# A change to a kernel

A Trainium2 kernel in Tile. Each change is traced through the code before it is run; then its result is given, and at the end why.

## The inputs

From the reference program:

~~~python
D_MODEL = 1024
BATCH = 1
SEQ = 2048
DEPTH = 1
DEC_BATCH = 8
DEC_SEQ = 4
PAST_LEN = 8192
PAGE_SIZE = 128
HEAD_DIM = 64
N_HEADS = 8
N_KV_HEADS = 2
GROUP = N_HEADS // N_KV_HEADS
ATTN_DIM = N_HEADS * HEAD_DIM
KV_DIM = N_KV_HEADS * HEAD_DIM
WINDOW = 128
BLOCK = WINDOW
ROPE_THETA = 500000.0
ROPE_DIM = HEAD_DIM // 4
CONV_DIM = D_MODEL // 2
CONV_WIDTH = 31
FFN_DIM = -(-8 * D_MODEL // (3 * 256)) * 256
RMS_EPS = 1e-6
LN_EPS = 1e-5
NEG_INF = -1e30
IN_SIZES = (ATTN_DIM, KV_DIM, KV_DIM, CONV_DIM, CONV_DIM, D_MODEL, D_MODEL)
IN_COLS = sum(IN_SIZES)
IN_SPLITS = tuple(int(s) for s in np.cumsum(IN_SIZES)[:-1])
kernel_name = "hybrid_conformer_conv_swa_sink_decoder_step"
_first_inputs = setup_inputs
_narrow_inputs = setup_inputs
~~~

The reference program's inputs, by name, type and shape:

~~~text
x_prompt: float32 [1, 2048, 1024]
x_sample: float32 [8, 4, 1024]
state_k_win: float32 [1, 8, 128, 2, 64]
state_v_win: float32 [1, 8, 128, 2, 64]
state_conv: float32 [1, 8, 30, 512]
c_prompt: float32 [1, 1024]
c_sample: float32 [8, 1024]
norm1_g: float32 [1, 1024]
norm2_g: float32 [1, 1024]
w_ada: float32 [1, 1024, 6144]
b_ada: float32 [1, 6144]
w_in: float32 [1, 1024, 3840]
sinks: float32 [1, 8]
w_attn_o: float32 [1, 512, 1024]
conv_w: float32 [1, 31, 512]
conv_b: float32 [1, 512]
conv_ln_g: float32 [1, 512]
conv_ln_b: float32 [1, 512]
w_conv_o: float32 [1, 512, 1024]
w_out: float32 [1, 1024, 1024]
w_ffn_in: float32 [1, 1024, 5632]
w_ffn_out: float32 [1, 2816, 1024]
final_norm_g: float32 [1024]
~~~

## The kernel

This version passes the check below. Parts that the changes do not touch are left out, as marked.

~~~python
from functools import partial
from contextlib import ExitStack
import numpy as np
import concourse.bass as bass
import concourse.tile as tile
from concourse import mybir
from concourse._compat import with_exitstack
F32 = mybir.dt.float32
F32R = mybir.dt.float32r
AF = mybir.ActivationFunctionType
ALU = mybir.AluOpType
AX = mybir.AxisListType
D = 1024
# ... lines 14 to 23 left out
KD = D // 128
# ... lines 25 to 30 left out
GROUPS = [
    dict(t0=0, w=1024, chunks=[(0, 512), (512, 512)], out=[(0, 336), (336, 336), (672, 352)]),
    dict(t0=1024, w=1056, chunks=[(0, 352), (352, 352), (704, 352)], out=[(0, 352), (352, 352), (704, 352)]),
]
PASSES = [
# ... lines 36 to 105 left out
class Builder:
    def __init__(self, ctx, tc, a, o):
# ... lines 108 to 110 left out
        P = bass.MemoryType.PSUM
        self.big = ctx.enter_context(tc.tile_pool(name="big", bufs=30))
        self.tmpp = ctx.enter_context(tc.tile_pool(name="tmpp", bufs=11))
        self.wrp = ctx.enter_context(tc.tile_pool(name="wrp", bufs=2))
# ... lines 115 to 117 left out
        self.pmm = ctx.enter_context(tc.tile_pool(name="pmm", bufs=4, space=P))
        self.pss = ctx.enter_context(tc.tile_pool(name="pss", bufs=2, space=P))
        self.ptt = ctx.enter_context(tc.tile_pool(name="ptt", bufs=2, space=P))
        self.xT_d = [[self.dram(f"xT{g}_{f}", (128, GROUPS[g]["w"])) for f in range(KD)] for g in range(2)]
        self.x2_d = {(g, c): self.dram(f"x2s{g}{c}", (KD, 128, 352)) for g, c in ((0, 2), (1, 1), (1, 2))}
        self.gate_d = [[self.dram(f"gate{g}_{m}", (128, GROUPS[g]["w"])) for m in range(16)] for g in range(2)]
        self.tasks = []
        self.soon = []
        self.task_t = 0.0
        self.task_dt = 4200
# ... lines 128 to 131 left out
        self.room = self.banks = 0
# ... lines 133 to 135 left out
    def slot(self, name, w=SLOT, dt=F32):
        return self.big.tile([128, w], dt, tag="s", name=name)
    def tmp(self, name, w=512, dt=F32):
        return self.tmpp.tile([128, w], dt, tag="tmp", name=name)
    def mm(self):
        return self.pmm.tile([128, 512], F32, tag="mm", name="mm")
    def ps(self):
        return self.pss.tile([128, 512], F32, tag="ps", name="ps")
    def pt(self):
        return self.ptt.tile([128, 512], F32, tag="pt", name="pt")
    def bank(self):
        self.banks += 1
        return self.mm() if self.banks % 3 else self.pt()
    def add_unit(self, key, fill):
        self.plan.append((key, fill, None))
    def add_parts(self, keys, fills):
        st = {}
        for j, key in enumerate(keys):
            self.plan.append((key, fills[j] if j < len(fills) else None, (st, j)))
    def w_dma(self):
# ... lines 156 to 158 left out
        if fill is not None:
            if i < self.n_boot:
                raw = self.slot("wr0", 1024)
            else:
                src = self.raw_from(i)
                raw = self.slot("wr", 1024) if src == "slot" else self.wrp.tile([128, 1024], F32, tag="wr", name="wr")
                self.raw_live[src] += 1
                self.room -= src == "slot"
# ... lines 167 to 174 left out
    def raw_from(self, i):
        key, _, part = self.plan[i]
        if self.raw_live["wr"] < 2:
            return "wr"
        spare = self.raw_extra and self.room > 0 and not self.raw_live["slot"]
        return "slot" if spare and (part is not None or key[0] == "fo") else None
    def raw_free(self, i):
        src = self.raw_src.pop(i)
        self.raw_live[src] -= 1
        self.room += src == "slot"
# ... lines 185 to 201 left out
    def w_conv(self):
        i = len(self.units)
        raw = self.raws[i]
        key, _, part = self.plan[i]
# ... lines 206 to 267 left out
        live = set(self.pair_of[self.done:])
# ... lines 269 to 279 left out
    def w_done(self, n=1):
        self.done += n
        self.w_prefetch()
    def build_plan(self):
# ... lines 284 to 325 left out
        order = self.in_order(0)
        for q, keys in ((2, []), (0, order[:2]), (3, order[2:3]), (1, order[3:4])):
            for u in range(4):
                self.add_unit(("ada", q, u), ada(q, u))
            for key in keys:
                add_in(key)
        self.n_boot = len(self.plan)
        self.boot_ada = {i for i, (key, *_) in enumerate(self.plan) if key[0] == "ada"}
# ... lines 334 to 338 left out
        for g in range(2):
            for n, key in enumerate(self.in_order(g)):
# ... lines 341 to 373 left out
        for p in range(1, KF // 2 - 1):
            out += [("G1", 2 * p), ("G2", p - 1), ("G1", 2 * p + 1)]
        return out + [("G1", KF - 2), ("G1", KF - 1), ("G2", KF // 2 - 2), ("G2", KF // 2 - 1)]
    def step(self, gens, i=0):
        try:
            return next(gens[i])
        except StopIteration:
            gens.pop(i)
            return 1
    def pump(self, slack=1400, lag=3500):
        if self.tasks and self.T.t >= self.task_t:
            self.task_t = max(self.task_t, self.T.t - 3000) + self.task_dt
            self.step(self.tasks)
        self.V.t = max(self.V.t, self.T.t - lag)
        self.w_prefetch()
        i = 0
        while i < len(self.soon):
            if self.step(self.soon, i) is None:
                i += 1
        i = 0
        while i < len(self.bg) and self.V.t < self.T.t + slack:
            if self.step(self.bg, i) is None:
                i += 1
    def drain(self):
        while self.tasks or self.bg:
            if self.tasks:
                self.step(self.tasks)
            i = 0
            while i < len(self.bg):
                if self.step(self.bg, i) is None:
                    i += 1
        self.V.t = self.T.t
    def run(self, gen):
        for _ in gen:
            pass
    def gemm(self, ps, cw, terms, hi_first=False, mid=False):
        n = len(terms)
        mms = []
        for wh, wl, xh, xl in terms:
            mms += [(0, wh, xh), (1, wh, xl), (0, wl, xh)]
        if hi_first:
            mms.sort(key=lambda t: t[0])
        for i, (_, w, x) in enumerate(mms):
            self.T.matmul(ps[:, :cw], w, x, start=(i == 0), stop=(i == 3 * n - 1))
            if mid and i == 3 * n // 2 - 1:
                self.pump()
    def gemm_tile(self, unit, act, c0, cw, nk=8, mo=0, hi_first=False, mid=False):
        wh = unit[0].rearrange("p (k m) -> p k m", k=nk)
        wl = unit[1].rearrange("p (k m) -> p k m", k=nk)
        ps = self.mm()
        s = slice(mo * 128, mo * 128 + 128)
# ... lines 425 to 431 stand in the diff
        for n, (c0, cw) in enumerate(chunks):
# ... lines 433 to 439 stand in the diff
                    self.w_done()
    def sample_cols(self, g, c0, cw):
        if g == 1 and c0 + cw == GROUPS[1]["w"]:
            return cw - NS, True
        return cw, False
    def bview(self, ap):
        return ap.rearrange("p (b t) -> p b t", t=S_LEN)
    def bvec(self, m, f):
        return m[:, f, 1:9].unsqueeze(2).to_broadcast([128, NB_S, S_LEN])
    def params_load(self):
        nc, a = self.nc, self.a
        crow = self.crow = self.slot("crow", 1024)
        nc.sync.dma_start(out=crow[0:1], in_=a["c_prompt"])
        nc.sync.dma_start(out=crow[1:9], in_=a["c_sample"])
        self.ident = self.const.tile([128, 128], F32, name="ident")
        nc.sync.dma_start(out=self.ident, in_=a["ident"])
    def params(self):
        nc, c, crow = self.nc, self.const, self.crow
        self.crow = None
        self.ones = c.tile([128, 128], F32, name="ones")
        self.V.memset(self.ones, 1.0)
        self.mean_d = c.tile([128, 1], F32, name="mean_d")
        self.V.memset(self.mean_d, 1.0 / D)
        self.mean_c = c.tile([128, 1], F32, name="mean_c")
        self.V.memset(self.mean_c, 1.0 / CD)
        self.mhalf = c.tile([128, 1], F32, name="mhalf")
        self.V.memset(self.mhalf, -0.5)
        self.rv = c.tile([128, 6, 3], F32, name="rv")
        self.V.memset(self.rv, 1.0)
        self.uh = c.tile([128, KC, CW - 1], F32, name="uh")
        self.V.memset(self.uh, 0.0)
        ps = self.pt()
        for k in range(KD):
            self.T.transpose(ps[:, k * 9:k * 9 + 9], crow[:9, k * 128:k * 128 + 128], self.ident[:9, :9])
        cT = self.cT = c.tile([128, KD, 18], F32, name="cT")
        self.V.memset(cT, 0.0)
        nc.scalar.activation(out=cT[:, :, :9], in_=ps[:, :72].rearrange("p (k b) -> p k b", b=9), func=AF.Silu)
        self.cs2 = c.tile([128, KD, 18], F32R, name="cs2")
        self.V.tensor_copy(self.cs2[:, :, :9], cT[:, :, :9])
        self.V.tensor_tensor(out=self.cs2[:, :, 9:], in0=cT[:, :, :9], in1=self.cs2[:, :, :9].bitcast(F32), op=ALU.subtract)
        self.mods = {n: c.tile([128, KD, 9], F32, name=f"mod_{n}") for n in self.MODN}
    def vec_load(self):
        nc, a, c = self.nc, self.a, self.const
        rows = self.vrows = self.slot("vrows", 128)
        r0 = 0
        self.vec = c.tile([128, 76], F32, name="vec")
        self.voff = {}
        for name, n in VROWS:
            nc.sync.dma_start(out=rows[r0:r0 + n], in_=a[name].rearrange("o (n p) -> (o n) p", p=128))
            self.voff[name] = r0
            r0 += n
    def vec_turn(self):
        r0 = sum(n for _, n in VROWS)
        rows, self.vrows = self.vrows, None
        ps = self.pt()
        self.T.transpose(ps[:, :r0], rows[:r0, :], self.ident[:r0, :r0])
        self.V.tensor_copy(self.vec, ps[:, :r0])
    def params2(self):
        nc, a, c = self.nc, self.a, self.const
        self.cw = c.tile([128, KC, CW], F32, name="cw")
        wr = self.slot("cwr", CD)
        nc.sync.dma_start(out=wr[:CW], in_=a["conv_w"][0])
        ps = self.pt()
# ... lines 503 to 531 left out
    def ada_unit(self, q, u):
# ... lines 533 to 535 left out
        if u == 0:
            self.ada_flush()
            self.ada_ps = self.mm()
        ps = self.ada_ps
# ... lines 540 to 547 left out
        self.w_done()
# ... lines 549 to 553 left out
        def tail():
            pt = ps
            for i in range(4):
                self.T.transpose(pt[:, i * 18:i * 18 + 18], row[:18, i * 128:i * 128 + 128], self.ident[:18, :18])
            n, f0 = self.MODN[q // 2], (q % 2) * 4
            dst = self.mods[n][:, f0:f0 + 4]
            p3 = pt[:, :72].rearrange("p (f b) -> p f b", f=4)
# ... lines 561 to 583 left out
    def x_cols(self, g, c0, w):
        if c0 >= 1024:
            return self.a["x_sample"].rearrange("b t d -> (b t) d")[c0 - 1024:c0 - 1024 + w]
        t0 = GROUPS[g]["t0"] + c0
# ... lines 588 to 595 left out
    def x_block(self, g, c0, cw, tiles, ss, keep, squares=True, act=False):
        nc = self.nc
        nf = min(KD, 512 // cw)
        for n, f0 in enumerate(range(0, KD, nf)):
            ps = self.mm() if squares is None and n % 4 > 1 else self.pt()
# ... lines 601 to 618 left out
    def x_squares(self, tiles, ss, vector=False):
# ... lines 620 to 627 left out
    def x_spill(self, g, c0, cw, keep):
        for f in range(KD):
# ... lines 630 to 635 left out
    def x_second(self):
        ss = self.ss1
        blocks = [(i * 256, 256) for i in range(4)] + [(1024, NS)]
        tiles = self.x_load(1, *blocks[0])
        yield None
        for i, (c0, cw) in enumerate(blocks):
# ... lines 642 to 645 left out
    def diag(self, r, t0, toks):
        dg = self.tmp("dg")
        full = sum(1 for _, w in toks if w == 128)
# ... lines 649 to 658 left out
    def diag_bcast(self, dg, toks):
        ps = self.ps()
        full = sum(1 for _, w in toks if w == 128)
# ... lines 662 to 699 left out
    def h_chunk(self, g, keep, rb, c0, cw, fs=range(KD)):
# ... lines 701 to 715 left out
    def h_second(self):
        rbs = []
        self.x_order = [(f, c0, cw) for c0, cw in GROUPS[1]["chunks"] for f in range(KD)]
        self.xs = []
        self.x_fetch(0)
        for c0, cw in GROUPS[1]["chunks"]:
# ... lines 722 to 728 left out
        for i, (c0, cw) in enumerate(GROUPS[1]["chunks"]):
            for _ in range(2):
# ... lines 731 to 738 left out
        for i, (c0, cw) in enumerate(GROUPS[1]["chunks"]):
            yield from self.h_chunk(1, None, rbs[i], c0, cw)
            rbs[i] = None
            self.h_ready = c0 + cw
    def in_evac(self, key):
        nc = self.nc
        kind, g, i = key
        W = GROUPS[g]["w"]
        if kind == "gb":
            sg = self.sg = self.slot("sg")
            def evac(ps, c0, cw):
                nc.scalar.activation(out=sg[:, c0:c0 + cw], in_=ps[:, :cw], func=AF.Sigmoid)
        elif kind == "ga":
            sg = self.sg
            u = self.u[i] = self.slot(f"u{i}", CW - 1 + 1024)
            self.V.tensor_copy(u[:, :CW - 1], self.uh[:, i])
            def evac(ps, c0, cw):
                pw, smp = self.sample_cols(g, c0, cw)
                self.V.tensor_tensor(out=u[:, CW - 1 + c0:CW - 1 + c0 + pw], in0=ps[:, :pw], in1=sg[:, c0:c0 + pw], op=ALU.mult)
                if smp:
                    self.V.tensor_tensor(out=self.us[:, i], in0=ps[:, pw:cw], in1=sg[:, c0 + pw:c0 + cw], op=ALU.mult)
        elif kind in "kvq":
            if kind == "k":
                self.cs = [self.slot("cosT"), self.slot("sinT")]
                t0 = GROUPS[g]["t0"]
                for s in range(2):
                    nc.sync.dma_start(out=self.cs[s][:, :W], in_=self.a["cs"][s][:, t0:t0 + W])
                self.sw = [self.slot(f"sw{s}") for s in range(2)]
                for s in self.sw:
                    nc.gpsimd.memset(s, 0.0)
                if g == 1:
                    nc.scalar.activation(out=self.kg[:, :128], in_=self.kg[:, 1024:1152], func=AF.Copy)
                dst = self.kg[:, 128:128 + W]
            elif kind == "v":
                dst = self.vT = self.slot("vT")
            else:
                dst = self.slot(f"q{i}")
                self.q.append(dst)
            def evac(ps, c0, cw):
                nc.scalar.activation(out=dst[:, c0:c0 + cw], in_=ps[:, :cw], func=AF.Copy)
        else:
            def evac(ps, c0, cw):
                st = self.tmp("gst")
                nc.scalar.activation(out=st[:, :cw], in_=ps[:, :cw], func=AF.Copy)
                nc.scalar.dma_start(out=self.gate_d[g][i][:, c0:c0 + cw], in_=st[:, :cw])
        return evac
    def in_done(self, key):
        nc = self.nc
        kind, g, i = key
        W = GROUPS[g]["w"]
        if kind == "ga":
            self.u_ready[i] = True
            self.V.tensor_copy(self.uh[:, i], self.u[i][:, 1024:1024 + CW - 1])
            if i == 0:
                self.bg.append(self.conv_gen(g))
        elif kind == "k":
            self.rope(self.kg[:, 128:128 + W], self.sw[0], W)
        elif kind == "q":
            then = (lambda: self.tasks.append(self.attn_gen(g))) if i == 3 else None
            self.rope(self.q[i][:, :W], self.sw[(i + 1) % 2], W, then)
            if i == 3:
                self.cs = self.sw = None
    def mixer_in(self, g, skip=0):
        order = self.in_order(g)[skip:]
# ... lines 803 to 810 stand in the diff
        for key in order:
            if key[0] == "k":
                while self.tasks:
                    self.step(self.tasks)
                self.gf = None
                self.task_dt = 4200
            self.gemm_group([key], self.h, g, self.in_evac)
            self.in_done(key)
            if key == ("gate", g, 14):
                self.gate_start(g)
            self.ada_next()
        self.h = None
    def boot_state(self):
        self.q = []
        self.u = [None] * KC
        self.u_ready = [False] * KC
    def rope(self, x, sw, W, then=None):
        nc = self.nc
        cos, sin = self.cs
        for b in (0, 64):
            nc.scalar.dma_start(out=sw[b:b + 8, :W], in_=x[b + 8:b + 16])
            nc.scalar.dma_start(out=sw[b + 8:b + 16, :W], in_=x[b:b + 8])
        nc.gpsimd.tensor_tensor(out=sw[:80, :W], in0=sw[:80, :W], in1=sin[:80, :W], op=ALU.mult)
        def rest():
            yield None
            self.V.tensor_tensor(out=x[:80], in0=x[:80], in1=cos[:80, :W], op=ALU.mult)
            yield None
            self.V.tensor_tensor(out=x[:80], in0=x[:80], in1=sw[:80, :W], op=ALU.add)
            if then is not None:
                yield None
                then()
        self.soon.append(rest())
    def hist_raws(self):
        raws = [self.tmp("hraw") for _ in range(2)]
        for r in range(2):
            self.nc.sync.dma_start(out=raws[r][:120], in_=self.a["state_conv"][0, r * 4:r * 4 + 4].rearrange("b t c -> (b t) c"))
        return raws
    def hist_load(self, raws):
        hist = [self.slot(f"hist{i}", 2 * NB_S * 34).rearrange("p (i b t) -> p i b t", i=2, b=NB_S) for i in range(2)]
        def fill():
            for r in range(2):
                ps = self.pt()
                for i in range(KC):
                    self.T.transpose(ps[:, i * 120:i * 120 + 120], raws[r][:120, i * 128:i * 128 + 128], self.ident[:120, :120])
                for i in range(KC):
                    self.V.tensor_copy(hist[i // 2][:, i % 2, r * 4:r * 4 + 4, :CW - 1],
                                       ps[:, i * 120:i * 120 + 120].rearrange("p (b t) -> p b t", t=CW - 1))
                raws[r] = None
                yield None
            for i in range(KC):
                self.V.tensor_copy(hist[i // 2][:, i % 2, :, CW - 1:], self.bview(self.us[:, i]))
        return hist, fill()
    def conv_state_out(self):
        nc, o = self.nc, self.o
        ps = self.pt()
# ... lines 866 to 870 left out
        ps = self.pt()
# ... lines 872 to 878 left out
    def conv_gen(self, g):
        nc, G = self.nc, GROUPS[g]
        W, chunks = G["w"], G["chunks"]
# ... lines 882 to 894 left out
        waiting = list(range(KC))
# ... lines 896 to 935 left out
        for c0, cw in chunks:
# ... lines 937 to 950 left out
        for c0, cw in chunks:
# ... lines 952 to 965 left out
    def rstd_bcast(self, g, sm, c0, cw, ones, eps):
# ... lines 967 to 969 left out
        ps = self.ps()
# ... lines 971 to 973 left out
        for t, (c, w) in enumerate(toks):
            self.T.matmul(ps[:w, t:t + 1], sm[:, c:c + w], ones, start=True, stop=True)
        full = sum(1 for _, w in toks if w == 128)
# ... lines 977 to 990 left out
    def v_block(self, g, n, i):
        nc = self.nc
        ps = self.pt()
# ... lines 994 to 1002 left out
        src = self.kg[:, (n + 1) * 128:(n + 2) * 128]
        c0 = (bi + 1) % 2 * 128
# ... lines 1005 to 1017 left out
    def attn_scores(self, qs, kv, mask):
# ... lines 1019 to 1022 left out
        P = []
        for j in range(4):
            ps = self.ps() if j < 2 else self.mm()
# ... lines 1026 to 1028 left out
            for n, keys in enumerate((self.kh, self.kl)):
                self.T.matmul(ps[:, :256 + KPAD], qs[:, j], keys[:, kv], start=(n == 0), stop=(n == 1))
# ... lines 1031 to 1047 left out
    def attn_transpose(self, st):
        nc = self.nc
        out = []
        for s in range(2):
            ps = self.pt()
# ... lines 1053 to 1059 left out
    def attn_pv(self, bi, kv, pt, parts):
        nc = self.nc
        o = self.mm()
        for s, (hi, lo) in enumerate(pt):
# ... lines 1064 to 1069 left out
    def attn_gen(self, g):
        nc = self.nc
        if g == 1:
            ps = self.pt()
# ... lines 1074 to 1128 left out
        W = GROUPS[g]["w"]
# ... lines 1130 to 1135 left out
    def sample_attn(self):
# ... lines 1137 to 1144 left out
        for half in range(2):
            ps = self.pt()
# ... lines 1147 to 1154 left out
        for c0, cw in ((0, 512), (512, 512), (1024, NS)):
            masks.append(self.tmp("smask"))
            nc.sync.dma_start(out=masks[-1][:, :cw], in_=a["smask"][:, c0:c0 + cw])
        for name, src in (("k", self.kg[:, 1152:1184]), ("v", self.vT[:, 1024:1056])):
            ps = self.pt()
# ... lines 1160 to 1168 left out
        acc = self.mm()
        for kv in range(2):
# ... lines 1171 to 1173 left out
            for i, (c0, cw) in enumerate(((0, 512), (512, 512), (1024, NS))):
# ... lines 1175 to 1194 left out
            for part in range(3):
# ... lines 1196 to 1206 left out
                ps = self.pt()
# ... lines 1208 to 1225 left out
    def split(self, src, W, name, eng=None):
# ... lines 1227 to 1231 left out
    def gate_start(self, g):
        self.gate_order = [(m, c0, cw) for m in range(16) for c0, cw in GROUPS[g]["out"]]
# ... lines 1234 to 1248 left out
    def mixer_out(self, g):
        nc, G = self.nc, GROUPS[g]
        W, chunks = G["w"], G["out"]
# ... lines 1252 to 1255 left out
        for m in range(8):
# ... lines 1257 to 1260 left out
            for c0, cw in chunks:
                gt = self.gate_next(g)
                ps = self.gemm_tile(wu, av, c0, cw, nk=4, mo=m % 2)
                self.V.tensor_tensor(out=t[:, c0:c0 + cw], in0=ps[:, :cw], in1=gt, op=ALU.mult)
                self.pump()
            if m % 2:
                self.w_done()
                self.ada_next()
        av = self.av = None
        self.drain()
        cv = self.cv
        mv = []
        for m in range(8):
            if m % 2 == 0:
                wu = self.w_next(("co", g, m // 2))
            hi, lo = self.slot("mh", dt=F32R), self.slot("ml", dt=F32R)
            mv.append((hi, lo))
            for c0, cw in chunks:
                t = self.gate_next(g)
                ps = self.gemm_tile(wu, cv, c0, cw, nk=4, mo=m % 2)
                s = slice(c0, c0 + cw)
                self.V.tensor_tensor(out=t, in0=ps[:, :cw], in1=t, op=ALU.mult)
                self.V.tensor_tensor(out=t, in0=t, in1=t2[m][:, s], op=ALU.add)
                nc.scalar.activation(out=hi[:, s], in_=t, func=AF.Copy)
                self.flush_low()
                self.low = partial(self.V.tensor_tensor, out=lo[:, s], in0=t, in1=hi[:, s].bitcast(F32), op=ALU.subtract)
                self.pump()
            t2[m] = None
            if m % 2:
                self.w_done()
                self.ada_next()
        self.flush_low()
        t = cv = self.cv = None
        self.sq = self.slot("sq")
        x2c = [self.pieces(3) for _ in chunks]
        xl = [[t[:, :cw] for t, _ in x2c[ci][:KD]] for ci, (_, cw) in enumerate(chunks)]
        def xload(m, part):
            if m < KD:
                for ci in part:
                    c0, cw = chunks[ci]
                    nc.sync.dma_start(out=xl[ci][m], in_=self.xT_d[g][m][:, c0:c0 + cw])
        def wo_evac(key, part):
            m = key[2]
            xload(m + 2, part)
            def evac(ps, c0, cw):
                s = slice(c0, c0 + cw)
                ci = chunks.index((c0, cw))
                x = xl[ci][m]
                self.residual(ps, x, "G1", m, cw, self.sample_cols(g, c0, cw)[1])
                if m == 0:
                    nc.scalar.activation(out=self.sq[:, s], in_=x, func=AF.Square)
                else:
                    q = self.tmp("sqt")
# ... lines 1314 to 1320 stand in the diff
            self.rl += [t[:, c0:c0 + cw] for hl in mv for t in hl]
            if (g, ci) in ((0, 2), (1, 1)):
                self.fl += x2c[ci]
            else:
                if (g, ci) == (1, 2):
                    self.x2_load((0, 2), x2c[ci])
                else:
                    self.x2_of[g, ci] = xl[ci]
                self.fl.append((x2c[ci][8][0], None))
            if not self.f_open:
                self.f_drop(self.fl)
            x2c[ci] = xl[ci] = None
            self.bg.insert(0, self.rv_gen(g, ci))
        xload(0, (0, 1))
        xload(1, (0, 1))
        for m in range(5):
            self.gemm_group([("wo", g, m)], mv, g, partial(wo_evac, part=(0, 1)), hi_first=(m == 0), chunks=chunks[:2])
            self.ada_next()
        self.ada_flush()
        keys = [("wo", g, m) for m in (5, 6, 7)]
        units = [self.w_next(k) for k in keys]
        evs = [wo_evac(k, (0, 1)) for k in keys]
        self.room, self.fl, self.rl, self.al = 4, [], [], []
        self.build_next(g)
        for ci in (0, 1):
            for u, ev in zip(units, evs):
                ps = self.gemm_tile(u, mv, *chunks[ci])
                if ci == 1:
                    self.w_done()
                ev(ps, *chunks[ci])
                self.pump()
            chunk_done(ci)
            if ci == 0:
                xload(0, (2,))
                xload(1, (2,))
        units = u = evs = ev = None
# ... lines 1357 to 1364 stand in the diff
        mv = xl = x2c = None
    def residual(self, ps, xs, Gn, m, cw, smp):
        pw = cw - NS if smp else cw
        self.V.scalar_tensor_tensor(out=xs[:, :pw], in0=ps[:, :pw], scalar=self.mods[Gn][:, m, 0:1], in1=xs[:, :pw], op0=ALU.mult, op1=ALU.add)
        if smp:
            t = self.small.tile([128, NS], F32, tag="rs", name="rs")
            self.V.tensor_tensor(out=self.bview(t), in0=self.bview(ps[:, pw:cw]), in1=self.bvec(self.mods[Gn], m), op=ALU.mult)
            self.V.tensor_tensor(out=xs[:, pw:cw], in0=xs[:, pw:cw], in1=t, op=ALU.add)
    def pieces(self, n, dt=F32):
        out = []
        for _ in range(n):
            t, used = self.slot("third", dt=dt), [3]
            out += [(t[:, i * 352:i * 352 + 352], used) for i in range(3)]
        return out
    def f_take(self):
        if not self.fl and self.room > 0:
            self.room -= 1
            self.fl = self.pieces(1)
        return self.fl.pop(0) if self.fl else None
    def f_drop(self, vals):
        for _, used in vals:
            if used is not None:
                used[0] -= 1
                self.room += used[0] == 0
        vals.clear()
    def r_take(self, cw):
        if len(self.rl) < 2 and self.room > 0:
            self.room -= 1
            self.r_new += 1
            self.rl += [t for t, _ in self.pieces(1, F32R)]
        return [self.rl.pop(0)[:, :cw] for _ in range(2)] if len(self.rl) > 1 else None
    def act_piece(self, cw):
        if not self.al and self.room + self.raw_live["slot"] > self.reserve:
            self.room -= 1
            self.a_new += 1
            self.al = [t for t, _ in self.pieces(1, F32R)]
        if self.al:
            return self.al.pop(0)[:, :cw], True
        return self.tmp("act", dt=F32R)[:, :cw], False
    def rv_gen(self, g, ci):
        c0, cw = GROUPS[g]["out"][ci]
        toks = self.tok_tiles(g, 0, cw)
# ... lines 1407 to 1413 stand in the diff
        w = toks[-1][1]
        self.V.tensor_scalar(out=vs[:, :n - 1], in0=ps[:, :n - 1], scalar1=RMS_EPS, scalar2=None, op0=ALU.add)
        self.V.tensor_scalar(out=vs[:w, n - 1:n], in0=ps[:w, n - 1:n], scalar1=RMS_EPS, scalar2=None, op0=ALU.add)
        ps = None
        self.nc.gpsimd.tensor_tensor(out=vs[:, :n], in0=vs[:, :n], in1=self.mhalf.to_broadcast([128, n]), op=ALU.pow)
        for _ in range(2):
            yield None
        self.rv_done.add((g, ci))
        if c0 + cw == GROUPS[g]["w"]:
            self.sq = None
            self.room += 1
        yield 0
    def f_rows(self, src):
        cw = GROUPS[src[0]]["out"][src[1]][1]
        while src not in self.rv_done:
# ... lines 1429 to 1435 stand in the diff
        cw = t.shape[1]
        smp = src == (1, 2)
        pw = cw - NS if smp else cw
        A, B = self.mods["A2"], self.mods["B2"]
        self.V.scalar_tensor_tensor(out=t[:, :pw], in0=x[:, :pw], scalar=A[:, f, 0:1], in1=rb[:, :pw], op0=ALU.mult, op1=ALU.mult)
        if smp:
            ts = self.bview(t[:, pw:])
            self.V.tensor_tensor(out=t[:, pw:], in0=x[:, pw:], in1=rb[:, pw:cw], op=ALU.mult)
            self.V.tensor_tensor(out=ts, in0=ts, in1=self.bvec(A, f), op=ALU.mult)
            self.V.tensor_tensor(out=ts, in0=ts, in1=self.bvec(B, f), op=ALU.add)
        self.nc.scalar.activation(out=t[:, :pw], in_=t[:, :pw], func=AF.Identity, bias=B[:, f, 0:1])
    def f_ahead(self):
        nc, V = self.nc, self.V
        sa, sb = PASSES[2]["src"]
        yield from self.f_rows(sa)
        ra = self.f_rb
        yield 0
        yield from self.f_rows(sb)
        rb = self.f_rb
        self.f_rb = None
        s0, s1, s2 = (self.kg[:, i * 352:i * 352 + 352] for i in range(3))
        s3 = self.mask[:, :352]
        hi, lo = (t.rearrange("p a b -> p (a b)")[:, :352] for t in (self.kh, self.kl))
        def load(t, src, f):
            nc.sync.dma_start(out=t, in_=self.x2_d[src][f])
        def out(name, k, v):
            nc.scalar.activation(out=hi, in_=v, func=AF.Copy)
            nc.gpsimd.tensor_tensor(out=lo, in0=v, in1=hi.bitcast(F32), op=ALU.subtract)
            yield 0
            for t, d in zip((hi, lo), self.op_d[name][k]):
                nc.sync.dma_start(out=d, in_=t.bitcast(F32))
            yield 0
        def minus(o, x, y):
            V.tensor_tensor(out=o, in0=x, in1=y, op=ALU.subtract)
        for k in range(4):
            load(s0, sa, k)
            load(s1, sb, k)
            load(s2, sb, k + 4)
            load(s3, sa, k + 4)
            yield 0
            self.f_value(s0, s0, sa, k, ra)
            yield from out("p1", k, s0)
            self.f_value(s1, s1, sb, k, rb)
            minus(s0, s1, s0)
            yield from out("p5", k, s0)
            self.f_value(s2, s2, sb, k + 4, rb)
            minus(s1, s2, s1)
            yield from out("p7", k, s1)
            yield from out("p3", k, s2)
            minus(s0, s2, s0)
            yield from out("p6", k, s0)
            self.f_value(s3, s3, sa, k + 4, ra)
            yield from out("p2", k, s3)
            minus(s3, s3, s0)
            yield from out("p4", k, s3)
    def f_reload(self):
        for name in PRODUCTS:
            self.h2[name] = []
            for k in range(4):
                while True:
                    hl = self.r_take(352)
                    if hl:
                        break
                    yield None
                for t, d in zip(hl, self.op_d[name][k]):
                    self.nc.sync.dma_start(out=t.bitcast(F32), in_=d)
                self.h2[name].append(tuple(hl))
                hl = t = None
                if k % 2:
                    yield 0
            self.h2_n += 1
        self.raw_extra = True
        self.rl = []
    def x2_fetch(self, n=1):
        while self.x2_order and len(self.xs) < 3 + n:
            src, f = self.x2_order.pop(0)
            t = self.tmp("xx")
            self.nc.scalar.dma_start(out=t[:, :352], in_=self.x2_d[src][f])
            self.xs.append(t[:, :352])
        return self.xs.pop(0) if n else None
    def f_split(self, name, vals, eng):
        for v, _ in vals:
            yield from self.f_half(name, v, eng)
        self.h2_n += 1
    def f_half(self, name, v, eng):
        while True:
            hl = self.r_take(v.shape[1])
            if hl:
                break
            yield None
        hi, lo = hl
        self.nc.scalar.activation(out=hi, in_=v, func=AF.Copy)
        eng.tensor_tensor(out=lo, in0=v, in1=hi.bitcast(F32), op=ALU.subtract)
        self.h2.setdefault(name, []).append((hi, lo))
        hl = hi = lo = None
        yield 0
    def build_next(self, p):
        self.h2, self.h2_n, self.r_new, self.a_new, self.f_open = {}, 0, 0, 0, True
        self.reserve = 7 if p == 2 else 1
        self.raw_extra = False
        self.x2_order = [((0, 2), f) for f in range(KD)] if p == 1 else []
        self.xs = []
        self.x2_fetch(0)
        self.bg.append(self.f_reload() if p == 2 else self.f_build(p))
    def f_build(self, p):
        V, Q = self.V, self.nc.gpsimd
        cw = PASSES[p]["cw"]
        def piece():
            while True:
                t = self.f_take()
                if t:
                    return t[0][:, :cw], t[1]
                yield None
        def minus(out, x, y):
            V.tensor_tensor(out=out, in0=x, in1=y, op=ALU.subtract)
        sa, sb = PASSES[p]["src"]
        yield from self.f_rows(sa)
        rb = self.f_rb
        a, b2 = [], []
        for f in range(KD):
            a.append((yield from piece()))
            self.f_value(a[f][0], self.x2_fetch() if p == 1 else self.x2_of[sa][f], sa, f, rb)
            yield 0
        self.f_rb = rb = None
        yield from self.f_split("p1", a[:4], V)
        yield from self.f_split("p2", a[4:], Q)
        yield from self.f_rows(sb)
        rb = self.f_rb
        for k in range(4):
            b1, t2 = self.tmp("b1")[:, :cw], self.tmp("t2")[:, :cw]
            b2.append((yield from piece()))
            self.f_value(b1, self.x2_of[sb][k], sb, k, rb)
            self.f_value(b2[k][0], self.x2_of[sb][k + 4], sb, k + 4, rb)
            yield 0
            minus(a[k][0], b1, a[k][0])
            minus(b1, b2[k][0], b1)
            minus(t2, b2[k][0], a[k][0])
            minus(a[k + 4][0], a[k + 4][0], t2)
            yield 0
            yield from self.f_half("p6", t2, V)
            yield from self.f_half("p7", b1, Q)
            b1 = t2 = None
        self.f_rb = rb = None
        self.h2_n += 2
        self.f_drop(self.fl)
        self.f_open = False
        t1, a = a[:4], a[4:]
        yield from self.f_split("p5", t1, V)
        self.f_drop(t1)
        yield from self.f_split("p3", b2, Q)
        self.f_drop(b2)
        yield from self.f_split("p4", a, V)
        self.f_drop(a)
        self.raw_extra = True
        self.rl = []
    def f_product(self, ps, name, p, f):
# ... lines 1592 to 1601 left out
        cw = PASSES[p]["cw"]
# ... lines 1603 to 1609 left out
        self.w_done()
        if f == KF - 1:
            ops = self.h2.pop(name)
            if name == PRODUCTS[-1]:
                ops = xh = xl = None
                self.room += 16 * (p < 2) + self.r_new
    def f_gate(self, p, f):
        nc, V, cw = self.nc, self.V, PASSES[p]["cw"]
# ... lines 1618 to 1623 left out
        tmp = lambda name: self.tmp(name)[:, :cw]
# ... lines 1625 to 1637 left out
        ps = product("p5")
        add(ub, ps, u3)
        add(u2, ps, u2)
        ps = None
# ... lines 1642 to 1645 left out
        add(u3, product("p4"), u3)
        out = []
        for g, u in ((ga, u3), (u2, ub)):
            V.tensor_tensor(out=u, in0=u, in1=g, op=ALU.mult)
            hi, lo = self.act_piece(cw), self.act_piece(cw)
            nc.scalar.activation(out=hi[0], in_=u, func=AF.Copy)
            nc.gpsimd.tensor_tensor(out=lo[0], in0=u, in1=hi[0].bitcast(F32), op=ALU.subtract)
            out.append((hi, lo))
        self.act[f] = out
        self.pump()
    def f_down(self, p, pair, last):
        P = PASSES[p]
        cw = P["cw"]
        fs = (2 * pair, 2 * pair + 1)
        def part(w, e, j):
            g, ci = P["src"][e]
            for i in range(4):
                m = j * 4 + i
                ps = self.bank()
                s = [slice(c + i * 128, c + i * 128 + 128) for c in (0, 512)]
                self.gemm(ps, cw, [(w[0][:, c], w[1][:, c], *(t for t, _ in self.act[f][e])) for f, c in zip(fs, s)])
                self.residual(ps, self.x2_of[g, ci][m], "G2", m, cw, (g, ci) == (1, 2))
                self.pump(*((500, 1500) if last and p == 2 else ()))
        if last and p == 2:
            w = [self.w_next(("fo", p, pair, j)) for j in range(2)]
            for e in (1, 0):
                for j in range(2):
                    part(w[j], e, j)
                self.tasks.append(self.final(p, e, self.x2_of.pop(P["src"][e])))
            self.w_done(2)
        else:
            for j in range(2):
                w = self.w_next(("fo", p, pair, j))
                for e in range(2):
                    part(w, e, j)
                self.w_done()
            if last:
                for e in range(2):
                    (self.finals if p == 0 else self.tasks).append(self.final(p, e, self.x2_of.pop(P["src"][e])))
        for f in fs:
            for hl in self.act.pop(f):
                self.al += [t for t, kept in hl if kept]
    def ffn(self, p):
        nc = self.nc
        self.act = {}
        order = self.ffn_order()
        for step, key in enumerate(order):
            last = step == len(order) - 1
            if key[0] == "G1":
                if p == 1 and key[1] == 1:
                    self.task_dt = 5500
                    self.tasks.append(self.f_ahead())
# ... lines 1698 to 1707 stand in the diff
                if p == 0:
                    self.h, self.h_ready, self.h2_free = [None] * KD, 0, True
                    self.bg.append(self.h_second())
                elif p == 1:
                    while self.tasks:
                        self.step(self.tasks)
                    self.room -= 1
# ... lines 1715 to 1721 stand in the diff
            self.f_down(p, key[1], last)
        self.al = []
        if p == 0:
# ... lines 1725 to 1730 stand in the diff
        for m, t in enumerate(self.x2_of[src]):
            self.nc.sync.dma_start(out=t, in_=self.x2_d[src][m])
    def final(self, p, e, x2):
        nc = self.nc
# ... lines 1735 to 1759 stand in the diff
            self.fin = None
    def final_out(self, p, t, w, ps, ss, ys, last):
        nc = self.nc
        ysam = self.o["y_sample"].rearrange("b t d -> (b t) d")
        for i in range(2):
            y, s = ys[i], slice(i * 512, i * 512 + 512)
            if p < 2 or i == 0 and not last:
                nc.scalar.activation(out=y[:w], in_=ps[i][:w], func=AF.Copy, scale=ss[:w, 0:1])
                nc.gpsimd.tensor_tensor(out=y[:w], in0=y[:w], in1=self.gf[:w, s], op=ALU.mult)
            else:
                self.V.scalar_tensor_tensor(out=y[:w], in0=ps[i][:w], scalar=ss[:w, 0:1], in1=self.gf[:w, s], op0=ALU.mult, op1=ALU.mult)
            k = min(w, T - t)
            if k > 0:
                nc.sync.dma_start(out=self.o["y_prompt"][0, t:t + k, s], in_=y[:k])
            if k < w:
                k = max(k, 0)
                nc.sync.dma_start(out=ysam[t + k - T:t + w - T, s], in_=y[k:w])
    def boot(self):
        nc = self.nc
        (c0, cw), (c1, _) = GROUPS[0]["chunks"]
        order = self.in_order(0)[:4]
        self.booting = True
        self.params_load()
        self.raw_to(4)
        x0 = self.x_load(0, c0, cw)
        self.vec_load()
        self.raw_to(11)
        self.params()
        self.conv_to(4)
        for u in range(4):
            self.ada_unit(2, u)
        def halves():
            pair = [self.slot(f"xT{f}", 1024) for f in range(KD // 2)]
            return [p[:, e:e + 512] for p in pair for e in (0, 512)]
        keep = halves()
        ss0 = self.const.tile([128, 2, 9], F32, name="ss0")
        self.ss1 = self.const.tile([128, 2, 9], F32, name="ss1")
        self.V.memset(self.ss1, 1.0)
        self.x_squares(x0, ss0, True)
        self.run(self.x_block(0, c0, cw, x0, ss0, keep, None))
        x0 = None
        self.vec_turn()
        self.ada_flush()
        self.x_rstd(ss0, 0, 4)
        toks = self.tok_tiles(0, c0, cw)
        dg = self.diag(ss0[:, 0], 0, toks)
        self.conv_to(8)
        self.ada_unit(0, 0)
        self.ada_unit(0, 1)
        self.ada_unit(0, 2)
        rb = self.diag_bcast(dg, toks)
# ... lines 1811 to 1814 left out
        self.h = [None] * KD
        self.boot_state()
        wu = [self.w_next(order[i]) for i in range(2)]
        pss = [self.mm() for _ in range(2)]
# ... lines 1819 to 1833 left out
        wu.append(self.w_next(order[2]))
# ... lines 1835 to 1837 left out
        pss.append(self.mm())
# ... lines 1839 to 1842 left out
        wu.append(self.w_next(order[3]))
# ... lines 1844 to 1856 left out
        evs = [self.in_evac(k) for k in order]
# ... lines 1858 to 1867 left out
        pss.append(self.mm())
# ... lines 1869 to 1882 left out
        pss = [self.mm() for _ in range(2)]
        for k in range(8):
            part(k, c1, (0, 1))
        for i, key in enumerate(order):
            ps = pss[i] if i < 2 else self.gemm_tile(wu[i], self.h, c1, cw)
            evs[i](ps, c1, cw)
            self.w_done()
# ... lines 1890 to 1892 left out
    def program(self):
# ... lines 1894 to 1897 left out
        self.x2_of, self.rv_done = {}, set()
        self.boot()
        for g in range(2):
# ... lines 1901 to 1904 left out
            if g == 0:
                while self.h_ready == 0:
# ... lines 1907 to 1923 left out
def kernel(**inputs):
# ... lines 1925 to 1942 left out
    return tuple(r.results[0][f"out_{name}"] for name, _ in _OUTS)
~~~

## The check

Each version is built for the chip and then run in the instruction-level simulator with its race detector on. The run must end, and the outputs must be finite and agree with the reference within bounds. A version can fail by a data race, a semaphore race, a deadlock, NaN or inf, wrong values, a read of memory that it has not written, or a refusal by the build. The simulator fills memory that was never written with NaN and refuses most reads of bytes that still belong to an earlier tile. Tile gives a tile its slot at its first write; tiles of one tag take their slots in the order in which the code first writes them, while other ready work may be reordered; a deadlock over slots is found when the kernel is built.

## Change 1, to the kernel above

~~~diff
--- before.py
+++ after.py
@@ -425,7 +425,7 @@
         self.gemm(ps, cw, [(wh[:, k, s], wl[:, k, s], act[k][0][:, c0:c0 + cw], act[k][1][:, c0:c0 + cw]) for k in range(nk)],
                   hi_first, mid)
         return ps
-    def gemm_group(self, keys, act, g, evac, hi_first=False, ready=None, chunks=None):
+    def gemm_group(self, keys, act, g, evac, hi_first=False, ready=None, chunks=None, mid=False):
         units = [self.w_next(k) for k in keys]
         evs = [evac(k) for k in keys]
         chunks = chunks or GROUPS[g]["chunks"]
@@ -433,7 +433,7 @@
             while ready is not None and ready() < c0 + cw:
                 self.step(self.bg)
             for u, ev in zip(units, evs):
-                ps = self.gemm_tile(u, act, c0, cw, hi_first=hi_first)
+                ps = self.gemm_tile(u, act, c0, cw, hi_first=hi_first, mid=mid)
                 ev(ps, c0, cw)
                 self.pump()
                 if n == len(chunks) - 1:
@@ -803,8 +803,8 @@
         if g == 1:
             self.boot_state()
             self.tasks += self.finals
-            self.task_dt = 4000
-            self.gemm_group(order[:3], self.h, g, self.in_evac, True, lambda: self.h_ready)
+            self.task_dt = 1900
+            self.gemm_group(order[:3], self.h, g, self.in_evac, True, lambda: self.h_ready, mid=True)
             for key in order[:3]:
                 self.in_done(key)
             order = order[3:]
@@ -1314,7 +1314,7 @@
                     nc.scalar.activation(out=q[:, :cw], in_=x, func=AF.Square)
                     self.V.tensor_tensor(out=self.sq[:, s], in0=self.sq[:, s], in1=q[:, :cw], op=ALU.add)
                 if (g, ci) in self.x2_d:
-                    nc.sync.dma_start(out=self.x2_d[g, ci][m][:, :cw], in_=x)
+                    nc.scalar.dma_start(out=self.x2_d[g, ci][m][:, :cw], in_=x)
             return evac
         def chunk_done(ci):
             c0, cw = chunks[ci]
@@ -1357,8 +1357,8 @@
         for m in range(8):
             u, ev = self.w_next(("wo", g, m)), wo_evac(("wo", g, m), (2,))
             ps = self.gemm_tile(u, mv, *chunks[2], mid=True)
+            self.w_done()
             ev(ps, *chunks[2])
-            self.w_done()
             self.pump()
         u = ev = ps = None
         chunk_done(2)
@@ -1407,7 +1407,7 @@
         n = len(toks)
         ps = self.ps()
         vs = self.rv[:, g * 3 + ci]
-        for _ in range(6 if ci == 2 else 2):
+        for _ in range(6 if ci == 2 else 4):
             yield None
         for t, (c, w) in enumerate(toks):
             self.T.matmul(ps[:w, t:t + 1], self.sq[:, c0 + c:c0 + c + w], self.mean_d, start=True, stop=True)
@@ -1429,7 +1429,7 @@
             yield None
         toks = self.tok_tiles(0, 0, cw)
         dg = self.diag(self.rv[:, src[0] * 3 + src[1]], 0, toks)
-        for _ in range(2):
+        for _ in range(3):
             yield None
         self.f_rb = self.diag_bcast(dg, toks)
     def f_value(self, t, x, src, f, rb):
@@ -1698,10 +1698,7 @@
                 if p == 2 and key[1] == 2:
                     while self.tasks:
                         self.step(self.tasks)
-                    self.room -= 6
                     self.reserve = 1
-                    for src in PASSES[2]["src"]:
-                        self.x2_load(src, self.pieces(3))
                 self.f_gate(p, key[1])
                 continue
             if key[1] == KF // 2 - 2:
@@ -1715,7 +1712,7 @@
                     a_new = self.a_new
                     self.build_next(2)
             if last:
-                self.task_dt = 3200
+                self.task_dt = 1700 if p == 1 else 3200
                 if p < 2:
                     self.gf = self.slot("gf", 1024)
                     nc.sync.dma_start(out=self.gf, in_=self.a["final_norm_g"].partition_broadcast(128))
@@ -1725,6 +1722,13 @@
             self.raw_extra = False
         elif p == 1:
             self.room += a_new
+    def x2_again(self, src):
+        pieces = self.pieces(3)
+        cw = GROUPS[src[0]]["out"][src[1]][1]
+        self.x2_of[src] = [t[:, :cw] for t, _ in pieces[:KD]]
+        for m, t in enumerate(self.x2_of[src]):
+            self.nc.sync.dma_start(out=t, in_=self.x2_d[src][m])
+            yield None
     def x2_load(self, src, pieces):
         cw = GROUPS[src[0]]["out"][src[1]][1]
         self.x2_of[src] = [t[:, :cw] for t, _ in pieces[:KD]]
@@ -1735,25 +1739,28 @@
         cw = PASSES[p]["cw"]
         for c, w in self.tok_tiles(0, 0, cw):
             end = p == 2 and e == 0 and c + w == cw
-            ps = (self.mm(), self.mm()) if end else (self.ps(), self.pt())
+            ps = (self.mm(), self.mm()) if end else (self.ps(), self.ps() if p == 1 else self.pt())
             ss = self.small.tile([128, 2], F32, tag="fs", name="fs")
             ys = [self.tmp("y"), self.tmp("y")]
             for i in range(2):
                 for f in range(4):
                     self.T.transpose(ps[i][:w, f * 128:f * 128 + 128], x2[i * 4 + f][:, c:c + w], self.ident)
                 nc.scalar.activation(out=ys[i][:w], in_=ps[i][:w], func=AF.Square, accum_out=ss[:w, i:i + 1])
+            if p < 2:
+                yield 0
             self.V.tensor_tensor(out=ss[:w, 0:1], in0=ss[:w, 0:1], in1=ss[:w, 1:2], op=ALU.add)
             self.V.tensor_scalar(out=ss[:w, 0:1], in0=ss[:w, 0:1], scalar1=1.0 / D, scalar2=RMS_EPS, op0=ALU.mult, op1=ALU.add)
             nc.gpsimd.tensor_tensor(out=ss[:w, 0:1], in0=ss[:w, 0:1], in1=self.mhalf[:w], op=ALU.pow)
             self.flush_final()
             self.fin = partial(self.final_out, p, PASSES[p]["t0"] + e * cw + c, w, ps, ss, ys, end)
             ps = ss = ys = None
+            yield 0
             if p < 2:
                 self.flush_final()
-            yield 0
+                yield 0
         if p == 1:
             x2 = None
-            self.room += 3
+            self.soon.append(self.x2_again(PASSES[2]["src"][e]))
     def flush_final(self):
         if self.fin is not None:
             self.fin()
~~~

### Trace

1. Hunks in order.
- `gemm_group` gains `mid`, passed to `gemm_tile`: a pump halfway through an accumulation, one "mm" bank open.
- `mixer_in(1)`: `task_dt` 4000 to 1900, `mid=True`.
- `wo_evac`: the spill to `x2_d` moves from the sync to the scalar queue.
- Chunk 2 of wo: `w_done()` before `ev`.
- `rv_gen`: 4 yields for 2 when ci is not 2. `f_rows`: 3 yields for 2.
- `ffn`, p=2, G1 2: `room -= 6` and both `x2_load` calls go; `reserve = 1` stays.
- `task_dt` becomes 1700 at the end of p=1.
- New generator `x2_again`: 3 "s" slots, 8 loads, one per step.
- `final`: p=1 takes two "ps" banks instead of ps+pt; there are more yields; `room += 3` is replaced by `soon.append(x2_again)`.

2. Mid pump in `mixer_in(1)`. Does a nested pump disturb the open group? The tasks are the p=0 finals, which write "ps" and "pt" banks, and two live tiles never share a bank. Any `first_mm` clear therefore stays in its own bank, as the Trainium skill states on its PSUM page (one 2 KiB bank by the written quadrants). The operand list is built before the first matmul, and `ready() < c0 + cw` is checked before the tile. Closed.

3. Scalar-queue spill. `x` is written by `residual` and then read by this DMA. The later readers are `x2_fetch`, `f_ahead` and `x2_again`. Queue order would not order them, but Tile follows these accesses and adds waits. The `dram` helper's body is left out; the issuing engine alone does not change which bytes are tracked.

4. `w_done()` before `ev`. The matmuls of `gemm_tile` are already written, so a new converted weight waits for those readers. `ev` reads `ps` and `x`, not the weights. Harmless.

5. Two "ps" banks in the p=1 final. Pool "pss" has 2 slots. A third "ps" tile would wait for `final_out`, whose ACT reads need `ss` and `self.gf`, neither of which waits on a "ps" tile. The next token tile comes after `flush_final`. No cycle here.

6. Does `x2_again` load piece m before `residual` uses it? Worst case: the tasks end in the `while self.tasks` loop at G1 2. `f_gate(2)` ends with `self.pump()`, which steps both generators once, so m=0 is out for both by then. `f_down(2, 0)` uses e=0, m=0, pumps (m=1 issued at the latest), uses m=1, pumps, and so on. At m=3, at least 4 loads are out. Each write precedes its read, and `x2_of[src]` exists under that key. The finals are the last to read old x2, so 3 slots leave and 3 enter.

7. Room accounting. The removed `room += 3` (twice) balances the removed `room -= 6`. But does anything between them rely on the raised value? `act_piece` does: it takes a slot only if `self.room + self.raw_live["slot"] > self.reserve`, and `build_next` still sets `self.reserve = 7 if p == 2`. Numbers are needed.

8. Room at the start of p=2. In `mixer_out(1)`: mv 16 slots, sq 1, x2c 9, room 4, total 30 = `bufs=30`.
- p=1: sq returns +1, giving 5. `f_build` needs 12 pieces; the 9 of `chunk_done(1)` come only after its first 8 are taken, so three slots are taken. The h2 operands need 7·4·2 = 56 pieces; rl offers 48, so `r_new` = 3. The drops return 3+3 slots. Steady: 5-3-3+6 = 5.
- Activations: 3 values of f by 4 pieces = 12, 4 slots, room 1.
- Last product: +16+3 gives 20; `room -= 1` for gf gives 19; `f_reload` takes 56 pieces = 19 slots, leaving 0.
- End of p=1: `room += a_new` gives 4.
- Cross-check: 30 - 19 (h2) - 6 (x2) - 1 (gf) = 4. It agrees.

9. p=2 before the change. Finals at `task_dt` 3200: 4 steps for each e, 8 in all, ending roughly 20 µs after the last `f_down`. One `f_gate` is about 7 products of 12 matmuls of 352 columns, near 12 µs. At the act of f=0, room is at most 7, not above 7: 4 tiles from "tmp". At f=1 room is 10: 10 > 7 and 9 > 7, so two slots hold its 4 pieces. Only 4 "tmp" tiles are held going into f=2.

10. p=2 after the change. Room stays 4. A raw in a slot moves 1 from room to `raw_live`, and the sum remains 4.
- f=0: all 7 products have been used, so the reload is complete. 4 > 7 is false, and `self.al` is empty (`self.al = []` after p=1). Four "act" tiles come from `self.tmp`.
- f=1: the same, four more. Now 8 of `bufs=11` are held.
- f=2: `reserve = 1` is set before `f_gate`, so its own act pieces would use slots, but its temporaries come first.

11. When do the 8 go? `act[0]` and `act[1]` are read by `f_down(2, 0)` with `fs = (0, 1)`, which follows G1 2. How many "tmp" tiles does `f_gate(2)` need at once? At `add(u3, product("p4"), u3)` the values `ga`, `u2`, `ub` and `u3` are all live, since `for g, u in ((ga, u3), (u2, ub))` reads them next. `tmp = lambda name: self.tmp(name)[:, :cw]` is their apparent source; their creation lines are left out. 8 + 4 = 12 against 11.

12. Can reordering save it? The fourth temporary waits for an act tile, whose release needs `f_down(2, 0)` matmuls. Those write `self.bank()` tiles, of tags "mm" and "pt", first written in code order after the products of f=2. A product whose evacuation needs the missing temporary keeps its bank, and `residual` and later tiles queue behind it. `f_down(2, 0)` must also read both activations for all 16 output tiles before any act tile is free, which takes more banks than exist. Bank waits on evacuation, evacuation on a tmp slot, tmp slot on later banks: a cycle.

13. Remaining places. Extra yields in `rv_gen` and `f_rows`: `rv_done` still gates the row use, and `self.sq` lives until its matmuls. `ss` and `ys` across the new yields: "tmp" holds 2 more for longer, which adds pressure but is not decisive.

14. Weighing. The data paths of `x2_again` look sound. The fault lies in the unchanged `reserve = 7` against a room that no longer rises by 6: two full sets of activations land in the 11-slot "tmp" pool. The forecast is a slot deadlock found at build in pass 2 at G1 2. The remaining doubt is the unseen creation of the temporaries in `f_gate`.

Verdict before the run: it deadlocks (chance of passing: 15 in 100).

### Result

The version deadlocked.

~~~text
DeadlockException: Deadlock detected!
Tile ub_23644 (needed by I-23658, InstTensorTensor from kernel.py::82) is waiting for a slot of tag 'tmp' of pool 'tmpp' (bufs=11); all of that tag's slots are held by act_23299, act_23300, act_23304, act_23305, act_23502, act_23503, act_23507, act_23508, ga_23580, u2_23560, u3_23620.
Tile wr_23687 (needed by I-23688, InstDMACopy from kernel.py::287) is waiting for a slot of tag 'wr' (without tag= or offset=, a tile's tag is its name) of pool 'wrp' (bufs=2); all of that tag's slots are held by wr_23498, wr_23598.
Tile mm_23740 (needed by I-23741, InstMatmult from kernel.py::82) is waiting for a slot of tag 'mm' (without tag= or offset=, a tile's tag is its name) of pool 'pmm' (bufs=4); all of that tag's slots are held by mm_23645, mm_23661, mm_23715, mm_23724.
If the tiles on a line above must be live at the same time, raise bufs= for their tag or give some of them another tag.
  line 1947, in kernel: with tile.TileContext(nc) as tc:
~~~

## Trying a fix

Steps 10, 11 and 14 hold: the eight act tiles plus ga, u2 and u3 fill the 11 "tmp" slots, so ub waits. The reserve of 7 protected six slots for `x2_load`; `x2_again` now replaces slots outside `room`, so `build_next` must reserve only 1.

~~~diff
--- before.py
+++ after.py
@@ -1532,5 +1532,5 @@
     def build_next(self, p):
         self.h2, self.h2_n, self.r_new, self.a_new, self.f_open = {}, 0, 0, 0, True
-        self.reserve = 7 if p == 2 else 1
+        self.reserve = 1
         self.raw_extra = False
         self.x2_order = [((0, 2), f) for f in range(KD)] if p == 1 else []
~~~

With `room` 4, f=0 takes two slots and f=1 one more: three slots give nine pieces, so none of their eight activations uses "tmp". At f=2 one piece remains and three come from "tmp", beside four temporaries: 7 of 11. The total stays 19 + 6 + 1 + 4 = 30. The remaining risk is a hidden fault in the left-out lines, such as bank pressure from the earlier pumps or the two "ps" banks in `final`. Chance of passing: 84 in 100.

The patched version passed the check.

The run confirms that the build finds an order and that the outputs pass; the patched version was not run on a chip. The patch cures the fault, adds no order and gives up no part of the change. The forecast counts up to f=2 only: at the end of `ffn_order` four values are live, 16 pieces. The last product of f = KF - 1 adds `self.r_new` to `room` before that value takes its four pieces, so these get slots, and of the other twelve three come from "tmp". The later `self.reserve = 1` in `ffn` is now redundant.

## Why change 1 failed

The deciding rule is that a threshold on a hand-kept budget must match what that budget still has to cover. It comes from the kernel's code: `act_piece` compares `room` with `reserve`, and falls back to `self.tmp`. Before the change, two returns of 3 lifted `room` past the threshold, by the estimate of step 9 in time for f=1, and the later `self.room -= 6` spent the six slots kept back. After it, nothing in pass 2 claims them through `room`.

On a chip. The build stops while the instructions are being ordered, so no program exists and nothing reaches a chip.

The trace in hindsight. Steps 7, 10 and 11 decided it, with the room of 4 from step 8. Step 8 says "3 values of f by 4 pieces = 12": the printed end of `ffn_order` leaves four values live, 16 pieces. The fourth takes its pieces after `f_product` has returned 16+3, so it takes two more slots and `a_new` is 6: room goes from 20 to 18, then 17 after gf, and 17 + 6 - 19 = 4, so room 4 stands. Step 12 says both activations are read "for all 16 output tiles before any act tile is free": each is read by 8, and those of e=0 are done after the twelfth. Step 3 lists the later readers of `x2_d` without `x2_load`, which `chunk_done` still calls for (0, 2). Step 5 gives `self.gf` to the ACT reads, but in pass 1 ACT reads the bank with `ss` alone and `nc.gpsimd.tensor_tensor` reads `self.gf`. None of these changes the outcome. Step 11 guessed at left-out creation lines, and the message confirms all four names. Step 9 rested on estimated timing, which no run shows.

To carry over. When a change removes a later return to a hand-kept slot budget, recompute every threshold compared with that budget, and count how many tiles then fall back to the shared pool before their first release.
